# A change to a kernel

A Trainium2 kernel in raw Bass. Each change is traced through the code before it is run; then its result is given, and at the end why.

## The inputs

From the reference program:

~~~python
D_MODEL = 2048
BATCH = 1
SEQ = 256
DEPTH = 2
DEC_BATCH = 8
DEC_SEQ = 4
PAST_LEN = 1024
PAGE_SIZE = 128
D_A = D_MODEL // 2
A_GROUPS = 8
A_CHUNK = 128
B_HEADS = 8
B_HEAD_DIM = (D_MODEL // 2) // B_HEADS
D_B = B_HEADS * B_HEAD_DIM
MOBA_BLOCK = 256
MOBA_TOPK = 3
Q_BLOCK = 128
D_C = D_MODEL
CONV_W = 31
N_AB = (DEPTH + 1) // 2
N_CONV = DEPTH // 2
EPS = 1e-6
NEG = -1e30
kernel_name = 'hybrid_chunkmlp_moba_conformer_decode_step'
_drawn_inputs = setup_inputs
def setup_inputs(seed: int = 0) -> dict:
    key = jax.random.key(seed)
    ks = jax.random.split(key, 32)
    f = jnp.float32
    n_pages = PAST_LEN // PAGE_SIZE
    n_phys = (DEC_BATCH * n_pages * 5) // 4
    nrm = lambda k, s, sc: jax.random.normal(k, s, f) * sc
    d_ab_in = 3 * D_A + 4 * D_B
    perm = jax.random.permutation(ks[5], n_phys)[:DEC_BATCH * n_pages]
    return {
        'x_prompt': nrm(ks[0], (BATCH, SEQ, D_MODEL), 1.0),
        'x_sample': nrm(ks[1], (DEC_BATCH, DEC_SEQ, D_MODEL), 1.0),
        'cache_b_k': nrm(ks[2], (N_AB, n_phys, PAGE_SIZE, B_HEADS, B_HEAD_DIM), 1.0),
        'cache_b_v': nrm(ks[3], (N_AB, n_phys, PAGE_SIZE, B_HEADS, B_HEAD_DIM), 1.0),
        'state_c_conv': nrm(ks[4], (N_CONV, DEC_BATCH, CONV_W - 1, D_C), 0.5),
        'page_table': perm.reshape(DEC_BATCH, n_pages).astype(jnp.int32),
        'c_prompt': nrm(ks[6], (BATCH, D_MODEL), 1.0),
        'c_sample': nrm(ks[7], (DEC_BATCH, D_MODEL), 1.0),
        'ada_w': nrm(ks[8], (DEPTH, D_MODEL, 3 * D_MODEL), 0.5 * D_MODEL ** -0.5),
        'ada_b': nrm(ks[9], (DEPTH, 3 * D_MODEL), 0.01),
        'norm_g': 1.0 + nrm(ks[10], (DEPTH, D_MODEL), 0.05),
        'ab_w_in': nrm(ks[11], (N_AB, D_MODEL, d_ab_in), D_MODEL ** -0.5),
        'a_ln_g': 1.0 + nrm(ks[12], (N_AB, D_A), 0.05),
        'a_ln_b': nrm(ks[13], (N_AB, D_A), 0.05),
        'a_ws': nrm(ks[14], (N_AB, A_GROUPS, A_CHUNK, A_CHUNK), A_CHUNK ** -0.5),
        'a_bs': 1.0 + nrm(ks[15], (N_AB, A_GROUPS, A_CHUNK), 0.1),
        'ab_w_out': nrm(ks[16], (N_AB, D_A + D_B, D_MODEL), (D_A + D_B) ** -0.5),
        'c_w_in': nrm(ks[17], (N_CONV, D_MODEL, 3 * D_C), D_MODEL ** -0.5),
        'c_conv_w': nrm(ks[18], (N_CONV, CONV_W, D_C), CONV_W ** -0.5),
        'c_conv_b': nrm(ks[19], (N_CONV, D_C), 0.01),
        'c_ln_g': 1.0 + nrm(ks[20], (N_CONV, D_C), 0.05),
        'c_ln_b': nrm(ks[21], (N_CONV, D_C), 0.05),
        'c_w_out': nrm(ks[22], (N_CONV, D_C, D_MODEL), D_C ** -0.5),
        'final_norm_g': 1.0 + nrm(ks[23], (D_MODEL,), 0.05),
    }
def setup_inputs(seed=0):
    import zlib
    import numpy as np
    out = dict(_drawn_inputs(seed))
    spreads = {}
    factors = {'ada_b': 3.653, 'a_bs': 5.728, 'c_conv_b': 8.0, 'c_ln_g': 8.0, 'c_ln_b': 8.0}
    for name, (base, spread) in spreads.items():
        noise = np.random.default_rng([zlib.crc32(name.encode()), seed]).standard_normal(out[name].shape)
        drawn = base * np.exp(spread * noise) if base else spread * noise
        out[name] = __import__('jax').numpy.asarray(drawn.astype(out[name].dtype))
    for name, factor in factors.items():
        out[name] = (out[name] * factor).astype(out[name].dtype)
    return out
~~~

## The kernel

This version passes the check below. Parts that the changes do not touch are left out, as marked.

~~~python
from contextlib import ExitStack
import concourse.bass as bass
from concourse import mybir
F32 = mybir.dt.float32
F32R = mybir.dt.float32r
I32 = mybir.dt.int32
ACT = mybir.ActivationFunctionType
ALU = mybir.AluOpType
AX = mybir.AxisListType
P = 128
D = 2048
KC = D // P
SEQ = 256
NS, DS = 8, 4
SR0 = SEQ
R = SEQ + NS * DS
HEADS, HD = 8, 128
# ... lines 18 to 23 left out
CW = 31
HALO = CW - 1
NC9 = 1 + NS
EPS = 1e-6
NEG = -1e30
QSCALE = HD ** -0.5
SLOPES = [2.0 ** (-8.0 * (h + 1) / HEADS) for h in range(HEADS)]
PAIRS_QKV, PAIRS_REST, PAIRS_OUT, PAIRS_AB, PAIRS_Z = 12, 16, 8, 16, 8
P_AB = PAIRS_QKV + PAIRS_REST + PAIRS_OUT
# ... lines 33 to 39 stand in the diff
def trunk(nc, x_prompt, x_sample, cache_k, cache_v, state_conv, page_table, c_prompt, c_sample, ada_w, ada_b,
          norm_g, ab_w_in, a_ln_g, a_ln_b, a_ws, a_bs, ab_w_out, c_w_in, c_conv_w, c_conv_b, c_ln_g, c_ln_b,
          c_w_out, final_norm_g, y_prompt, y_sample, k_prompt, v_prompt, k_sample, v_sample, a_v_sample,
          conv_prompt, conv_sample):
    ada_v = ada_w.rearrange("l (k p) n -> l p k n", p=P)
    win_v = ab_w_in[0].rearrange("(k p) n -> p k n", p=P)
# ... lines 46 to 50 left out
    xp_v = x_prompt[0]
    xs_v = x_sample.rearrange("s i d -> (s i) d")
# ... lines 53 to 59 left out
    with ExitStack() as ctx:
        def sb(name, shape, dt=F32):
            return ctx.enter_context(nc.sbuf_tensor(name, shape, dt))
        def sem(name):
            return ctx.enter_context(nc.semaphore(name))
        XT = sb("XT", [P, KC, R])
        HH = sb("HH", [P, KC, R], F32R)
        HL = sb("HL", [P, KC, R], F32R)
        NACT = 56 * R
        ACTS = sb("ACTS", [P, NACT])
        WRAW = sb("WRAW", [P, 4, 4, 256])
        WHI = sb("WHI", [P, 4, 4, 256], F32R)
        WLO = sb("WLO", [P, 4, 4, 256], F32R)
        XR = sb("XR", [P, 4, 2048])
        CT = sb("CT", [P, KC, 32])
        ADA = sb("ADA", [P, 48, NC9])
        VT = sb("VT", [P, 208])
        IDENT = sb("IDENT", [P, P])
        ONES = sb("ONES", [P, P])
        SCR = sb("SCR", [P, 3 * R])
        CWT = sb("CWT", [P, KC, CW])
        RT = sb("RT", [P, 4])
        PS = ctx.enter_context(nc.psum_tensor("PS", [P, 8, 512], F32))
        ACC = [0, 1, 2, 3]
# ... lines 84 to 90 stand in the diff
        V_ALNG, V_ALNB = VT[:, 32:40], VT[:, 40:48]
        V_CB, V_CLNG, V_CLNB = VT[:, 48:64], VT[:, 64:80], VT[:, 80:96]
        V_FIN = VT[:, 96:112]
        V_ADAB = VT[:, 112:208]
        def A(lo, n, parts=P):
            return ACTS[0:parts, lo:lo + n]
        def chunks(first, n):
            return A(first * R, n * R).rearrange("p (c r) -> p c r", r=R)
        Q, K, V = chunks(0, 8), chunks(8, 8), chunks(16, 8)
        U, VA = chunks(32, 8), chunks(40, 8)
        KSM = A(15744, 160)
# ... lines 102 to 106 left out
        QROW, SLROW, SLOFF = KSM[:, 90:91], KSM[:, 91:92], KSM[:, 92:96]
        OMASK = KSM[:, 96:160].rearrange("p (b n) -> p b n", b=2)
# ... lines 109 to 117 stand in the diff
        ROWSEED = A(13824, P)
# ... lines 119 to 142 left out
        GP = SEQ + HALO + NS * EXPOS
        GLU = A(0, KC * GP).rearrange("p (c n) -> p c n", n=GP)
        Y = HF
        STROW = [GLU[0:120, :, HALO + P * t:HALO + P * t + P] for t in range(2)]
        EX = A(HOFF + KC * R, EXPOS * TAPROWS).rearrange("p (o l) -> p o l", l=TAPROWS)
# ... lines 148 to 154 stand in the diff
        s_setup_pe = sem("setup_transposed")
        s_setup_cp = sem("setup_copied")
        s_silu, s_crow = sem("cond_silu"), sem("cond_loaded")
# ... lines 158 to 164 left out
            "final_by_dve", "y_stored"))
# ... lines 166 to 175 stand in the diff
        s_act, s_dve, s_pool = sem("act_chain"), sem("dve_chain"), sem("pool_chain")
        s_stat, s_root = sem("statistic_ready"), sem("root_ready")
        s_rowt, s_rowc, s_rowc2 = sem("kv_rows_turned"), sem("kv_rows_copied"), sem("kv_rows_out")
        s_qs = sem("q_scaled")
# ... lines 180 to 203 left out
        xt_tr, xt_cp, acc_part = sem("x_turned"), sem("x_copied"), sem("partial_sums_taken")
        x_sq, x_diag, x_rb, s_sc = sem("x_row_squares"), sem("x_factors_spread"), sem("x_factors_summed"), sem("scale_ready")
        s_cw, s_cwt = sem("conv_weights_loaded"), sem("conv_weights_turned")
        s_xn = sem("x_times_factor")
# ... lines 208 to 215 left out
        def link(eng, who, ins):
            chain_n[who] += 1
            ins.then_inc(chain_sem[who], 1)
            eng.wait_ge(chain_sem[who], chain_n[who])
        def bc(ap, shape):
            return ap.to_broadcast(shape)
        def part(ap):
            return ap.rearrange("p c (s i) -> p c s i", i=DS)
        def store(eng, dst, src):
# ... lines 225 to 232 stand in the diff
                return win_v, 4 * (i % 4), 256 * col
# ... lines 234 to 243 stand in the diff
                act.wait_ge(w_used, i - 3)
            act.activation(WHI[:, i % 4], WRAW[:, i % 4], ACT.Copy).then_inc(w_hi, 1)
        def lo(eng, i):
            c = i % 4
            eng.wait_ge(w_hi, i + 1)
            eng.tensor_tensor(WLO[:, c], WRAW[:, c], WHI[:, c].bitcast(F32), ALU.subtract).then_inc(w_lo[c], 1)
        def product(pe, i, kk, n, k, banks, start, stop, read=None):
            c, out = i % 4, PS[:, banks[n], 0:R]
            whi, wlo = WHI[:, c, kk, n * P:(n + 1) * P], WLO[:, c, kk, n * P:(n + 1) * P]
            first = pe.matmul(out, whi, HH[:, k, :], start=start, stop=False)
            if read is not None:
                first.then_inc(read, 1)
            pe.matmul(out, whi, HL[:, k, :], start=False, stop=False)
            return pe.matmul(out, wlo, HH[:, k, :], start=False, stop=stop)
# ... lines 258 to 264 stand in the diff
                pe.wait_ge(w_lo[i % 4], i // 4 + 1)
            last = product(pe, i, kk, g % 2, 4 * c + kk, bank_pair(job), c == 0 and kk == 0, c == 3 and kk == 3, read)
            if g == 7:
                last.then_inc(w_used, 1)
        def rest_chunk(pe, n):
            for g in range(8):
                rest_part(pe, n, g)
# ... lines 272 to 278 stand in the diff
                pe.wait_ge(s_hl, KC + k + 1)
                for n in range(2):
                    last = product(pe, i, kk, n, k, bank_pair(q), h == 0 and kk == 0, h == 1 and kk == 3)
            last.then_inc(w_used, 1)
            if block is not None:
                ada_sum(pe, 16 + block, block, M1)
        def load_pair(sp, p, w_v, col):
            for c in range(4):
                sp.wait_ge(w_lo[c], p)
                sp.dma_start(WRAW[:, c], w_v[:, 4 * c:4 * c + 4, col:col + 256]).then_inc(w_raw[c], 16)
# ... lines 289 to 294 left out
        def products(pe, p, parity, inputs, turn=None):
            pe.wait_ge(acc_free, JO + p - 1)
            for c in range(4):
# ... lines 298 to 303 left out
                last.then_inc(w_used, 1)
                if c == 1 and turn is not None:
                    final_turn(pe, turn)
        def need(x, c):
            return 32 * min(x, 16) + 64 * max(0, min(x, 32) - 16) + 32 * max(0, x - 32)
# ... lines 309 to 315 stand in the diff
                             ada_v[layer, :, k:k + 2, col:col + 512]).then_inc(x_rdy[c], 16)
        def load_ada4(sp, x, a):
            for c in range(4):
                load_ada(sp, x, a, c)
        def ada_quarter(pe, x, a, bank, c):
            if a and c == 0:
                pe.wait_ge(ada_done, a)
            pe.wait_ge(x_rdy[c], need(x + 1, c))
            for kk in range(4):
                src = XR[:, c, kk * 512:(kk + 1) * 512].rearrange("p (m j b) -> p j m b", m=4, j=4)
                for j in range(4):
                    dst = PS[32 * j:32 * j + 32, bank, 0:P].rearrange("p (m b) -> p m b", m=4)
                    last = pe.matmul(dst, CT[:, 4 * c + kk, :], src[:, j],
                                     start=c == 0 and kk == 0, stop=c == 3 and kk == 3)
            last.then_inc(x_used[c], 1)
        def ada_sum(pe, x, a, bank, between=None):
            for c in range(4):
                ada_quarter(pe, x, a, bank, c)
# ... lines 334 to 376 stand in the diff
            link(dve, "dve", dve.tensor_tensor(sc, sc, bc(V_NORM[:, 16 * layer:16 * layer + 16].unsqueeze(2), [P, 16, NC9]), ALU.mult))
        def add_gated(dve, used, parity, n, seq):
            dve.wait_ge(w_used, used)
# ... lines 380 to 390 left out
            dve.tensor_tensor(xs, acc, xs, ALU.add).then_inc(s_res, 1)
            dve.wait_ge(s_res, seq + 1)
            dve.sem_inc(acc_free, 1)
        def root(act, n):
            act.wait_ge(s_stat, n)
            act.activation(RB, RB, ACT.Sqrt).then_inc(s_root, 1)
        def lo_part(dve, src, k, dst, count):
# ... lines 398 to 409 stand in the diff
                            (a_ln_b.rearrange("l (k p) -> (l k) p", p=P), 8),
                            (c_conv_b.rearrange("l (k p) -> (l k) p", p=P), 16),
# ... lines 412 to 441 stand in the diff
                pe.wait_ge(xt_cp, k - 3)
            for t, rows in ((0, P), (1, P), (2, NS * DS)):
# ... lines 444 to 522 stand in the diff
                link(dve, "dve", dve.tensor_scalar(OTMP[:, b, :], IOTA4, QROW, None, ALU.is_le))
            link(dve, "dve", dve.tensor_tensor(OTMP, OTMP, OMASK, ALU.mult))
            link(dve, "dve", dve.tensor_scalar(OTMP, OTMP, -NEG, NEG, ALU.mult, ALU.add))
            for n in range(NBLK):
                dve.tensor_scalar(SLOFF[:, n:n + 1], SLROW, float(BLOCK * n), None, ALU.mult)
# ... lines 528 to 551 stand in the diff
            pool.affine_select(out=IDENT[:], in_=IDENT[:], compare_op=ALU.not_equal, fill=1.0, base=0,
                               pattern=[[-1, P]], channel_multiplier=1).then_inc(s_ident, 1)
            pool.memset(ONES[:], 1.0).then_inc(s_ident, 1)
            pool.memset(RT[:, 3:4], EPS)
            pool.memset(RT[:, 0:3], 1.0).then_inc(s_ident, 1)
# ... lines 557 to 569 left out
                    last = pool.memset(OMASK[32 * j:32 * j + 32, b, DS * s:DS * s + DS], 1.0)
# ... lines 571 to 576 stand in the diff
                                         allow_small_or_imprecise_dtypes=True))
            pool.affine_select(out=PMASK[:, 0:P], in_=PMASK[:, 0:P], compare_op=ALU.is_ge, fill=-1e33, base=0,
                               pattern=[[-1, P]], channel_multiplier=1)
# ... lines 580 to 653 stand in the diff
# ... lines 654 to 656 left out
        def row_fill(pe, f):
            t, rt, half = FILLS[f]
            rows = P if rt < 2 else NS * DS
# ... lines 660 to 715 left out
        def prompt_out(pe, g):
# ... lines 717 to 724 left out
            pe.matmul(PS[:, M3, P:2 * P], v0, pt[:, P:2 * P], start=True, stop=False)
# ... lines 726 to 740 stand in the diff
            pe.wait_ge(ada_done, 12)
# ... lines 742 to 801 left out
        def prompt_take(dve, g):
            dve.wait_ge(s_po, g + 1)
            dve.tensor_copy(Q[:, g, 0:SEQ], PS[:, M3, 0:SEQ]).then_inc(s_pf, 1)
        def prompt_dve(dve):
            row_copy(dve, 7).then_inc(s_rowc2, 1)
# ... lines 807 to 816 stand in the diff
# ... lines 817 to 899 left out
        def k_pe(pe):
# ... lines 901 to 930 left out
# ... lines 931 to 937 stand in the diff
            act.wait_ge(zt_rdy, x + 1)
            act.sem_inc(acc_free, 1)
# ... lines 940 to 960 left out
        def row_exp(act, b):
            act.wait_ge(s_max, b + 1)
            act.activation(SROW, SROW, ACT.Exp, bias=NMAX, accum_out=ZSUM).then_inc(s_exp, 1)
        def k_act(act):
            act.wait_ge(s_kv, 16 * 5)
            act.wait_ge(s_po, HEADS)
            for u in range(8):
                for c in range(4):
                    k_save(act, u, c, 0)
                    if c % 2 == 0:
                        hi(act, 67 + 2 * u + c // 2)
# ... lines 972 to 978 stand in the diff
# ... lines 979 to 1163 left out
                    last.then_inc(g_vt, 1)
# ... lines 1165 to 1171 stand in the diff
            act.wait_ge(w_used, 109 + k // 4)
            act.wait_ge(zt_use, 5 + k // 2)
            act.activation(HH[:, k, :], VA[:, k, :], ACT.Copy).then_inc(s_hh, 1)
# ... lines 1175 to 1212 left out
        def mix_samples(dve):
# ... lines 1214 to 1216 left out
            for s in range(DS):
# ... lines 1218 to 1222 left out
                if s:
                    link(dve, "dve", dve.tensor_tensor(MIXS[:, :, :, s:], MIXS[:, :, :, s:], MIXT[:, :, :, s:], ALU.add))
# ... lines 1225 to 1231 stand in the diff
            va = VA[:, 2 * x:2 * x + 2, :]
# ... lines 1233 to 1433 left out
        def norm1_act(act):
# ... lines 1435 to 1446 left out
            act.wait_ge(w_used, 4 * P_AB)
            for k in range(KC):
                if k == 2:
                    state_copy(act, 5)
                if k == 4:
                    hi(act, 4 * P_AB + 2)
                    state_copy(act, 6)
                    state_copy(act, 7)
                if k == 8:
                    hi(act, 4 * P_AB + 3)
                act.wait_ge(s_hf, 4 + (k + 1 if k < 4 else k // 4 + 4))
                act.activation(HH[:, k, :], HF[:, k, :], ACT.Identity, bias=ADA[:, k, 0:1]).then_inc(s_hh, 1)
        def norm1_dve(dve):
            rb = PS[:, M2, 0:R]
            dve.wait_ge(s_root, 3)
            dve.reciprocal(rb, RB).then_inc(s_stat, 1)
            dve.wait_ge(s_stat, 3)
            def samples(q):
                hs = HF[:, 4 * q:4 * q + 4, SR0:R]
# ... lines 1466 to 1792 left out
        def out1_dve(dve):
# ... lines 1794 to 1817 left out
            dst, src, rows, rt = row_view(9)
            dve.tensor_scalar(dst, src, RT[:, 0:1], None, ALU.mult).then_inc(f_end0, 1)
            dve.tensor_scalar(YROW[2][:, 0:1536], YROW[2][:, 0:1536], RT[0:NS * DS, 2:3], None, ALU.mult)
            dst, src, rows, rt = row_view(11)
            dve.tensor_scalar(dst, src, RT[0:rows, 2:3], None, ALU.mult).then_inc(f_end0, 1)
        def out1_pool(pool):
# ... lines 1824 to 1827 left out
            for s in range(NS):
# ... lines 1829 to 1844 stand in the diff
# ... lines 1845 to 1976 left out
~~~

## The check

Each version is built for the chip and then run in the instruction-level simulator with its race detector on. The run must end, and the outputs must be finite and agree with the reference within bounds. A version can fail by a data race, a semaphore race, a deadlock, NaN or inf, wrong values, a read of memory that it has not written, or a refusal by the build. The simulator fills memory that was never written with NaN and refuses most reads of bytes that still belong to an earlier tile. The race detector takes semaphore waits and drains, with what follows from them, as order. Queue order serves between TensorE's matmuls and transposes, except in the row-tile case below; on another engine it does not order a compute instruction's write after an earlier compute instruction's read, whatever the distance. It also counts as data races, when nothing orders them, two engines on one PSUM bank and 32-partition quadrant, reads included; two matmuls from different row tiles of one tiling mode into one bank and quadrant; and two Pool instructions in which different Q7 cores both read or both write the same 16 partitions, the cores being counted from each operand's start partition. A wait on an engine's compute instruction covers its earlier compute instructions. Most reads of SBUF or PSUM bytes last written under another tensor's name are refused, padding included.

## Change 1, to the kernel above

~~~diff
--- before.py
+++ after.py
@@ -33,7 +33,9 @@
 P_Z = P_AB + PAIRS_AB
 P_OUT1 = P_Z + PAIRS_Z
 NQKV = 4 * PAIRS_QKV
-JO = NQKV + 16 + 16 - P_AB
+NPART = 2 * NQKV
+JO = NPART + 16 + 16 - P_AB
+QKV_ORDER = (4, 5, 6, 7, 0, 1, 2, 3, 8, 9, 10, 11)
 X_AB, A_AB = 36, 20
 TAPROWS = 72
 EXPOS = HALO + DS
@@ -84,7 +86,6 @@
         M0, M1, M2, M3 = 4, 5, 6, 7
         RB = SCR[:, 0:R]
         SQ = [SCR[:, R:2 * R], SCR[:, 2 * R:3 * R]]
-        ADAS = SCR[:, R:R + 512]
         ADAT = SCR[:, R:R + P]
         RZ = RT[:, 0:2]
         V_NORM = VT[:, 0:32]
@@ -109,9 +110,9 @@
         PST = A(15904, 16)
         PTAB = A(16064, 64, 1).bitcast(I32)
         XROW = [A(0, D), A(2048, D), A(4096, D, 32)]
-        CROW = A(6144, D, 32)
+        CONDS, CONDP = A(7424, P), A(7552, P, KC)
         VROWS1, VROWS2 = A(8192, P, 112), A(8320, P, 96)
-        CWROW = A(4608, CW * P, KC)
+        CWROW = A(6912, 512, 124).rearrange("p (t c) -> p t c", t=4)
         HOFF = KC * (SEQ + HALO + NS * EXPOS)
         HF = A(HOFF, KC * R).rearrange("p (c r) -> p c r", r=R)
         DIAG = A(13536, R)
@@ -148,7 +149,7 @@
         Z = XR[:].rearrange("p a n -> p (a n)")[:, 0:KC * R].rearrange("p (c r) -> p c r", r=R)
         YROW = [A(HOFF, D), A(HOFF + D, D), A(HOFF + 2 * D, D, 32)]
         s_rows = [sem(f"rows_loaded{t}") for t in range(3)]
-        s_cz = sem("crow_zeroed")
+        s_cz = sem("cond_zeroed")
         s_vec = sem("vectors_loaded")
         s_ptab = sem("page_table_loaded")
         s_ident = sem("identity_built")
@@ -166,10 +167,10 @@
         w_raw = [sem(f"w_raw{c}") for c in range(4)]
         w_lo = [sem(f"w_lo{c}") for c in range(4)]
         w_hi, w_used = sem("w_hi"), sem("w_used")
-        acc_free = sem("acc_free")
+        acc_free, s_half = sem("acc_free"), sem("half_chunk_done")
         x_rdy = [sem(f"x_rdy{c}") for c in range(4)]
         x_used = [sem(f"x_used{c}") for c in range(4)]
-        ada_cp, ada_tr, ada_part, ada_done = sem("ada_copied"), sem("ada_turned"), sem("ada_reduced"), sem("ada_done")
+        ada_tr, ada_done = sem("ada_turned"), sem("ada_done")
         s_sq, s_sqmm, va_sum = sem("squares_ready"), sem("squares_summed"), sem("va_chunks_added")
         s_pen = sem("penalty_added")
         s_hf, s_hh, s_hl = sem("rows_normalised"), sem("input_hi"), sem("input_lo")
@@ -225,8 +226,6 @@
             eng.dma_start(dst, src).then_inc(s_out, 16)
             OUTS[0] += 1
         def w_src(i):
-            if i < 48:
-                return win_v, 4 * (i // 12), 256 * (12 + i % 12)
             if i < 112:
                 r = (i - 48) // 4
                 col = (4 + r, 24 + r - 4, r - 8, 8 + r - 12)[r // 4]
@@ -234,10 +233,17 @@
             x, h = (i - 112) // 2 % 8, (i - 112) % 2
             return wout_v, 8 * ((i - 112) // 16) + 4 * h, 256 * x
         def w_load(sp, i):
-            c, (view, k, col) = i % 4, w_src(i)
+            c = i % 4
             if i >= 4:
                 sp.wait_ge(w_lo[c], i // 4)
-            sp.dma_start(WRAW[:, c], view[:, k:k + 4, col:col + 256]).then_inc(w_raw[c], 16)
+            if i < NQKV:
+                k, col = 2 * (i // 6), 256 * (12 + QKV_ORDER[2 * (i % 6)])
+                sp.dma_start(halves(WRAW, c), win_v[:, k:k + 2, col:col + 512]).then_inc(w_raw[c], 16)
+            else:
+                view, k, col = w_src(i)
+                sp.dma_start(WRAW[:, c], view[:, k:k + 4, col:col + 256]).then_inc(w_raw[c], 16)
+        def halves(w, c):
+            return w[:, c].rearrange("p k n -> p (k n)").rearrange("p (k n) -> p k n", k=2)
         def hi(act, i):
             act.wait_ge(w_raw[i % 4], 16 * (i // 4) + 16)
             if i >= 4:
@@ -258,7 +264,7 @@
         def bank_pair(job):
             return ACC[0:2] if job % 2 == 0 else ACC[2:4]
         def rest_part(pe, n, g, read=None):
-            i, job, c, kk = 48 + n, 48 + n // 4, n % 4, g // 2
+            i, job, c, kk = 48 + n, NPART + n // 4, n % 4, g // 2
             if g == 0:
                 if c == 0:
                     pe.wait_ge(acc_free, job - 1)
@@ -272,7 +278,7 @@
         def out_chunk(pe, y, block=None):
             i, q, h = 112 + y, y // 2, y % 2
             if h == 0:
-                pe.wait_ge(acc_free, 64 + q - 1)
+                pe.wait_ge(acc_free, NPART + 16 + q - 1)
             pe.wait_ge(w_lo[i % 4], i // 4 + 1)
             for kk in range(4):
                 k = 8 * (q // 8) + 4 * h + kk
@@ -309,7 +315,13 @@
         def load_ada(sp, x, a, c):
             if x:
                 sp.wait_ge(x_used[c], x)
-            layer, col = (0, 512 * (a // 2 + 4 * (a % 2))) if a < 8 else (0, 512 * a) if a < 12 else (1, 512 * (a - 12))
+            if a < 8:
+                for part_of in range(2):
+                    col = D * part_of + 256 * a
+                    sp.dma_start(XR[:, c, :].rearrange("p (k n) -> p k n", k=4)[:, :, 256 * part_of:256 * part_of + 256],
+                                 ada_v[0, :, 4 * c:4 * c + 4, col:col + 256]).then_inc(x_rdy[c], 16)
+                return
+            layer, col = (0, 512 * a) if a < 12 else (1, 512 * (a - 12))
             for half in range(2):
                 k = 4 * c + 2 * half
                 sp.dma_start(XR[:, c, half * 1024:(half + 1) * 1024].rearrange("p (k n) -> p k n", k=2),
@@ -334,43 +346,19 @@
                 if between is not None:
                     between(c)
         def ada_home(dve, x, a, bank):
-            b, layer = (a // 2 + 4 * (a % 2), 0) if a < 8 else (a, 0) if a < 12 else (a - 12, 1)
             dve.wait_ge(x_used[3], x + 1)
             dve.transpose(ADAT, PS[:, bank, 0:P]).then_inc(ada_tr, 1)
             dve.wait_ge(ada_tr, a + 1)
+            if a < 8:
+                dst, bias = (t.rearrange("p (t c) r -> p t c r", t=2)[:, :, 2 * a:2 * a + 2] for t in
+                             (ADA[:, 0:32, :], bc(V_ADAB[:, 0:32].unsqueeze(2), [P, 32, NC9])))
+                src = ADAT.rearrange("p (t c r) -> p t c r", t=2, c=2)[:, :, :, 0:NC9]
+                dve.tensor_tensor(dst, src, bias, ALU.add).then_inc(ada_done, 1)
+                return
+            b, layer = (a, 0) if a < 12 else (a - 12, 1)
             bias = V_ADAB[:, 48 * layer + 4 * b:48 * layer + 4 * b + 4]
             dve.tensor_tensor(ADA[:, 4 * b:4 * b + 4, :], ADAT.rearrange("p (m r) -> p m r", m=4)[:, :, 0:NC9],
                               bc(bias.unsqueeze(2), [P, 4, NC9]), ALU.add).then_inc(ada_done, 1)
-        def first_sum(pe, x, a, bank, between=None):
-            if a:
-                pe.wait_ge(ada_done, a)
-            for c in range(4):
-                pe.wait_ge(x_rdy[c], need(x + 1, c))
-                for kk in range(4):
-                    last = pe.matmul(PS[32 * kk:32 * kk + 32, bank, :], CT[:, 4 * c + kk, :],
-                                     XR[:, c, kk * 512:(kk + 1) * 512], start=c == 0, stop=c == 3)
-                last.then_inc(x_used[c], 1)
-                if between is not None:
-                    between(c)
-        def first_copy(act, x, a, bank):
-            act.wait_ge(x_used[3], x + 1)
-            if a:
-                act.wait_ge(ada_tr, a)
-            act.activation(ADAS, PS[:, bank, :], ACT.Copy).then_inc(ada_cp, 1)
-        def first_turn(pe, a):
-            pe.wait_ge(ada_cp, a + 1)
-            for m in range(4):
-                last = pe.transpose(PS[:, M1, m * P:(m + 1) * P], ADAS[:, m * P:(m + 1) * P], IDENT[:])
-            last.then_inc(ada_tr, 1)
-        def first_home(dve, a):
-            b = 4 * a
-            dve.wait_ge(ada_tr, a + 1)
-            dst = ADA[:, 4 * b:4 * b + 4, :]
-            src = PS[:, M1, :].rearrange("p (m j r) -> p m r j", m=4, j=4)[:, :, 0:NC9, :]
-            dve.tensor_reduce(dst, src, AX.X, ALU.add).then_inc(ada_part, 1)
-            dve.wait_ge(ada_part, a + 1)
-            bias = V_ADAB[:, 4 * b:4 * b + 4]
-            dve.tensor_tensor(dst, dst, bc(bias.unsqueeze(2), [P, 4, NC9]), ALU.add).then_inc(ada_done, 1)
         def scale_times_gain(dve, layer):
             sc = ADA[:, 16:32, :]
             link(dve, "dve", dve.tensor_scalar(sc, sc, 1.0, None, ALU.add))
@@ -398,12 +386,25 @@
             dve.wait_ge(s_hh, count + 1)
             dve.tensor_tensor(HL[:, dst, :], src[:, k, :], HH[:, dst, :].bitcast(F32), ALU.subtract).then_inc(s_hl, 1)
         def start_act(act):
-            act.wait_ge(s_cz, 1)
-            act.dma_start(CROW[0:1, :], c_prompt).then_inc(s_crow, 16)
-            act.dma_start(CROW[1:NC9, :], c_sample).then_inc(s_crow, 16)
-            act.dma_start(XROW[0], xp_v[0:P]).then_inc(s_rows[0], 16)
-            act.dma_start(XROW[1], xp_v[P:2 * P]).then_inc(s_rows[1], 16)
-            act.dma_start(XROW[2], xs_v).then_inc(s_rows[2], 16)
+            act.dma_start(CONDS, c_sample.rearrange("s (k p) -> (s k) p", p=P)).then_inc(s_crow, 16)
+            act.dma_start(CONDP, c_prompt.rearrange("s (k p) -> (s k) p", p=P)).then_inc(s_crow, 16)
+            act.wait_ge(s_ident, 2)
+            act.activation(SCR[:, 0:1], ONES[:, 0:1], ACT.Silu)
+            act.wait_ge(s_crow, 32)
+            act.activation(CONDS, CONDS, ACT.Silu)
+            act.activation(CONDP, CONDP, ACT.Silu).then_inc(s_silu, 1)
+            act.wait_ge(s_ident, 3)
+            for t, rows in ((0, P), (1, P), (2, NS * DS)):
+                act.wait_ge(s_rows[t], 16)
+                if t == 2:
+                    act.wait_ge(x_sq, 1)
+                act.activation(XSQ[t], XROW[t], ACT.Square, accum_out=RT[0:rows, t:t + 1]).then_inc(x_sq, 1)
+            hi(act, 0)
+            act.wait_ge(s_stat, 1)
+            act.activation(RT[:, 0:3], RT[:, 0:3], ACT.Sqrt).then_inc(s_root, 1)
+            modulate(act, 0)
+            hi(act, 1)
+        def small_loads(sp):
             at = 0
             for t, rows in ((norm_g.rearrange("l (k p) -> (l k) p", p=P), 32),
                             (a_ln_g.rearrange("l (k p) -> (l k) p", p=P), 8),
@@ -412,30 +413,12 @@
                             (c_ln_g.rearrange("l (k p) -> (l k) p", p=P), 16),
                             (c_ln_b.rearrange("l (k p) -> (l k) p", p=P), 16),
                             (final_norm_g.rearrange("(k p) -> k p", p=P), 16)):
-                act.dma_start(VROWS1[at:at + rows, :], t).then_inc(s_vec, 16)
+                sp.dma_start(VROWS1[at:at + rows, :], t).then_inc(s_vec, 16)
                 at += rows
-            act.dma_start(VROWS2, ada_b.rearrange("l (k p) -> (l k) p", p=P)).then_inc(s_vec, 16)
-            act.dma_start(PTAB, page_table.rearrange("(a s) t -> a (s t)", a=1)).then_inc(s_ptab, 16)
-            act.wait_ge(s_crow, 32)
-            act.activation(CROW, CROW, ACT.Silu).then_inc(s_silu, 1)
-            act.wait_ge(s_ident, 3)
-            for t, rows in ((0, P), (1, P), (2, NS * DS)):
-                act.wait_ge(s_rows[t], 16)
-                if t == 2:
-                    act.wait_ge(x_sq, 1)
-                act.activation(XSQ[t], XROW[t], ACT.Square, accum_out=RT[0:rows, t:t + 1]).then_inc(x_sq, 1)
-            act.wait_ge(s_stat, 1)
-            act.activation(RT[:, 0:3], RT[:, 0:3], ACT.Sqrt).then_inc(s_root, 1)
-            first_copy(act, 0, 0, M0)
-            hi(act, 0)
-            act.wait_ge(xt_tr, KC)
-            act.wait_ge(s_setup_pe, 2)
-            act.dma_start(CWROW.rearrange("k (w p) -> k w p", p=P),
-                          c_conv_w[0].rearrange("w (k p) -> k w p", p=P)).then_inc(s_cw, 16)
-            first_copy(act, 1, 1, M0)
-            modulate4(act, 0)
-            for i in range(1, 4):
-                hi(act, i)
+            sp.dma_start(VROWS2, ada_b.rearrange("l (k p) -> (l k) p", p=P)).then_inc(s_vec, 16)
+            sp.dma_start(CWROW, c_conv_w[0].rearrange("w (k p) -> (w k) p", p=P).rearrange("(t r) p -> r t p", t=4)
+                         ).then_inc(s_cw, 16)
+            sp.dma_start(PTAB, page_table.rearrange("(a s) t -> a (s t)", a=1)).then_inc(s_ptab, 16)
         XSQ = [A(HOFF, D), A(HOFF + D, D), A(HOFF, D, NS * DS)]
         def x_turn(pe, k):
             if k >= 4:
@@ -444,79 +427,90 @@
                 last = pe.transpose(PS[:, ACC[k % 4], t * P:t * P + rows], XROW[t][:, k * P:(k + 1) * P],
                                     IDENT[0:rows, 0:rows])
             last.then_inc(xt_tr, 1)
+        def keep_warm(pe, bank, count):
+            for _ in range(count):
+                pe.matmul(PS[:, bank, 0:P], ONES[:], ONES[:], start=True, stop=True)
         def start_pe(pe):
-            pe.wait_ge(s_ident, 3)
+            pe.wait_ge(s_ident, 2)
+            keep_warm(pe, M1, 12)
             pe.wait_ge(s_silu, 1)
-            for k in range(KC):
-                last = pe.transpose(PS[:, M3, k * 32:(k + 1) * 32], CROW[:, k * P:(k + 1) * P], IDENT[0:32, 0:32])
-            last.then_inc(s_setup_pe, 1)
+            pe.transpose(PS[:, M3, 0:P], CONDS, IDENT[:])
+            pe.transpose(PS[:, M3, P:P + KC], CONDP, IDENT[0:KC, 0:KC]).then_inc(s_setup_pe, 1)
+            keep_warm(pe, M1, 16)
+            for t in range(3):
+                pe.wait_ge(s_rows[t], 16)
+            for k in range(8):
+                x_turn(pe, k)
             pe.wait_ge(s_setup_cp, 1)
-            def between(c):
-                if c == 2:
-                    for t in range(3):
-                        pe.wait_ge(s_rows[t], 16)
-                    for k in range(4):
-                        x_turn(pe, k)
-            first_sum(pe, 0, 0, M0, between)
-            for k in range(4, 8):
+            ada_quarter(pe, 0, 0, M0, 0)
+            for k in range(8, 13):
+                x_turn(pe, k)
+            ada_quarter(pe, 0, 0, M0, 1)
+            for k in range(13, KC):
                 x_turn(pe, k)
             pe.wait_ge(s_vec, 8 * 16)
             pe.transpose(PS[:, M2, 0:112], VROWS1, IDENT[0:112, 0:112])
             pe.transpose(PS[:, M2, 112:208], VROWS2, IDENT[0:96, 0:96]).then_inc(s_setup_pe, 1)
-            for k in range(8, KC):
-                x_turn(pe, k)
-            first_turn(pe, 0)
             pe.wait_ge(s_consts, 1)
-            pe.wait_ge(s_setup_cp, 2)
-            pe.transpose(PS[:, M2, 0:P], ROWSEED, IDENT[:]).then_inc(s_setup_pe, 1)
+            pe.transpose(PS[:, M2, 256:384], ROWSEED, IDENT[:]).then_inc(s_setup_pe, 1)
             pe.wait_ge(x_diag, 1)
             for t, rows in ((0, P), (1, P), (2, NS * DS)):
                 last = pe.matmul(PS[:, M3, t * P:t * P + rows], ONES[0:rows, :], DIAG[0:rows, t * P:t * P + rows],
                                  start=True, stop=True)
             last.then_inc(x_rb, 1)
-            first_sum(pe, 1, 1, M0)
-            first_turn(pe, 1)
+            ada_quarter(pe, 0, 0, M0, 2)
+            pe.wait_ge(s_cw, 16)
+            for t in range(4):
+                last = pe.transpose(PS[:, M1, 124 * t:124 * t + 124], CWROW[:, t, :], IDENT[0:124, 0:124])
+            last.then_inc(s_cwt, 1)
+            ada_quarter(pe, 0, 0, M0, 3)
+            pe.wait_ge(xt_cp, KC)
+            keep_warm(pe, ACC[3], 24)
         def x_copy(dve, k):
             dve.wait_ge(xt_tr, k + 1)
             dve.tensor_copy(XT[:, k, :], PS[:, ACC[k % 4], 0:R]).then_inc(xt_cp, 1)
-        def x_scaled(dve, kg):
-            ks = slice(4 * kg, 4 * kg + 4)
-            dve.tensor_tensor(HF[:, ks, :], XT[:, ks, :], bc(RB.unsqueeze(1), [P, 4, R]), ALU.mult).then_inc(s_xn, 1)
+        def x_scaled(dve, k, n):
+            ks = slice(k, k + n)
+            dve.tensor_tensor(HF[:, ks, :], XT[:, ks, :], bc(RB.unsqueeze(1), [P, n, R]), ALU.mult).then_inc(s_xn, n)
         def start_dve(dve):
-            dve.memset(CROW, 0.0).then_inc(s_cz, 1)
+            dve.memset(CT[:], 0.0).then_inc(s_cz, 1)
             dve.wait_ge(s_setup_pe, 1)
-            dve.tensor_copy(CT[:], PS[:, M3, :].rearrange("p (k c) -> p k c", c=32)).then_inc(s_setup_cp, 1)
-            for k in range(8):
+            dve.wait_ge(s_cz, 1)
+            dve.tensor_copy(CT[:, :, 1:NC9], PS[:, M3, 0:P].rearrange("p (s k) -> p k s", k=KC))
+            dve.tensor_copy(CT[:, :, 0:1], PS[:, M3, P:P + KC].unsqueeze(2)).then_inc(s_setup_cp, 1)
+            for k in range(12):
                 x_copy(dve, k)
-            dve.wait_ge(s_setup_pe, 2)
-            dve.tensor_copy(VT[:], PS[:, M2, 0:208]).then_inc(s_setup_cp, 1)
             dve.wait_ge(x_sq, 3)
             link(dve, "dve", dve.tensor_scalar(RT[:, 0:3], RT[:, 0:3], 1.0 / D, EPS, ALU.mult, ALU.add))
             dve.reciprocal(RT[:, 0:3], RT[:, 0:3]).then_inc(s_stat, 1)
-            for k in range(8, KC):
+            for k in range(12, KC):
                 x_copy(dve, k)
             dve.wait_ge(s_root, 1)
             for t, rows in ((0, P), (1, P), (2, NS * DS)):
                 last = dve.tensor_scalar(DIAG[0:rows, t * P:t * P + rows], IDENT[0:rows, 0:rows], RT[0:rows, t:t + 1], None,
                                          ALU.mult)
             last.then_inc(x_diag, 1)
-            first_home(dve, 0)
             dve.wait_ge(s_setup_pe, 3)
-            dve.tensor_copy(QROW, PS[:, M2, 0:1])
-            link(dve, "dve", dve.tensor_copy(SLROW, PS[:, M2, 32:33]))
+            link(dve, "dve", dve.tensor_copy(VT[:], PS[:, M2, 0:208]))
+            sb1 = V_ADAB[:, 16:32]
+            dve.tensor_scalar(sb1, sb1, 1.0, None, ALU.add).then_inc(s_setup_cp, 1)
             dve.wait_ge(x_rb, 1)
             link(dve, "dve", dve.tensor_copy(RB, PS[:, M3, 0:R]))
             dve.wait_ge(xt_cp, KC)
-            x_scaled(dve, 0)
-            first_home(dve, 1)
-            scale4(dve, 0)
-            for k in range(4):
+            x_scaled(dve, 0, 2)
+            dve.tensor_copy(QROW, PS[:, M2, 256:257])
+            link(dve, "dve", dve.tensor_copy(SLROW, PS[:, M2, 288:289]))
+            dve.wait_ge(s_cwt, 1)
+            dve.tensor_copy(CWT[:], PS[:, M1, 0:KC * CW].rearrange("p (w k) -> p k w", k=KC)).then_inc(s_setup_cp, 1)
+            dve.wait_ge(s_setup_cp, 3)
+            ada_home(dve, 0, 0, M0)
+            scale(dve, 0)
+            lows(dve, 0)
+            lo(dve, 1)
+            x_scaled(dve, 2, 2)
+        def lows(dve, a):
+            for k in (2 * a, 2 * a + 1):
                 lo_part(dve, HF, k, k, k)
-            for i in range(1, 4):
-                lo(dve, i)
-            for kg in range(1, 4):
-                x_scaled(dve, kg)
-            own_mask(dve)
         def own_mask(dve):
             dve.wait_ge(s_consts, 2)
             for b in range(2):
@@ -528,24 +522,23 @@
             for b in range(2):
                 last = dve.scalar_tensor_tensor(OMASK[:, b, :], IOTA4, SLROW, OTMP[:, b, :], ALU.mult, ALU.add)
             last.then_inc(s_setup_cp, 1)
-        def scale4(dve, kg):
-            ks = slice(4 * kg, 4 * kg + 4)
-            sc = ADA[:, 16 + 4 * kg:20 + 4 * kg, :]
-            dve.wait_ge(ada_done, 2 * kg + 2)
-            link(dve, "dve", dve.tensor_scalar(sc, sc, 1.0, None, ALU.add))
-            dve.tensor_tensor(sc, sc, bc(V_NORM[:, ks].unsqueeze(2), [P, 4, NC9]), ALU.mult).then_inc(s_sc, 1)
-            dve.wait_ge(s_sc, kg + 1)
-            dve.wait_ge(s_xn, kg + 1)
+        def scale(dve, a):
+            ks = slice(2 * a, 2 * a + 2)
+            sc = ADA[:, 16 + 2 * a:18 + 2 * a, :]
+            dve.wait_ge(ada_done, a + 1)
+            dve.tensor_tensor(sc, sc, bc(V_NORM[:, ks].unsqueeze(2), [P, 2, NC9]), ALU.mult).then_inc(s_sc, 1)
+            dve.wait_ge(s_sc, a + 1)
+            dve.wait_ge(s_xn, 2 * a + 2)
             hs = part(HF[:, ks, SR0:R])
-            link(dve, "dve", dve.tensor_tensor(hs, hs, bc(sc[:, :, 1:NC9].unsqueeze(3), [P, 4, NS, DS]), ALU.mult))
-            dve.tensor_tensor(hs, hs, bc(ADA[:, ks, 1:NC9].unsqueeze(3), [P, 4, NS, DS]), ALU.add).then_inc(s_hf, 1)
-        def modulate4(act, kg):
-            act.wait_ge(s_sc, kg + 1)
-            act.wait_ge(s_xn, kg + 1)
-            for k in range(4 * kg, 4 * kg + 4):
+            link(dve, "dve", dve.tensor_tensor(hs, hs, bc(sc[:, :, 1:NC9].unsqueeze(3), [P, 2, NS, DS]), ALU.mult))
+            dve.tensor_tensor(hs, hs, bc(ADA[:, ks, 1:NC9].unsqueeze(3), [P, 2, NS, DS]), ALU.add).then_inc(s_hf, 1)
+        def modulate(act, a):
+            act.wait_ge(s_sc, a + 1)
+            act.wait_ge(s_xn, 2 * a + 2)
+            for k in (2 * a, 2 * a + 1):
                 link(act, "act", act.activation(HF[:, k, 0:SEQ], HF[:, k, 0:SEQ], ACT.Identity,
                                                 bias=ADA[:, k, 0:1], scale=ADA[:, 16 + k, 0:1]))
-                act.wait_ge(s_hf, kg + 1)
+                act.wait_ge(s_hf, a + 1)
                 act.activation(HH[:, k, :], HF[:, k, :], ACT.Copy).then_inc(s_hh, 1)
         def start_pool(pool):
             link(pool, "pool", pool.memset(IDENT[:], 0.0))
@@ -571,6 +564,8 @@
             link(pool, "pool", last)
             pool.sem_inc(s_consts, 1)
             lo(pool, 0)
+            for i in range(6, NQKV):
+                lo(pool, i)
             pool.wait_ge(s_hl, KC)
             pool.iota(PMASK[:, 0:P], [[1, P]], base=0, channel_multiplier=-1, allow_small_or_imprecise_dtypes=True)
             link(pool, "pool", pool.iota(PMASK[:, P:384], [[1, 2 * P]], base=-P, channel_multiplier=-1,
@@ -580,74 +575,91 @@
             pool.affine_select(out=PMASK[:, P:384], in_=PMASK[:, P:384], compare_op=ALU.is_ge, fill=-1e33, base=P,
                                pattern=[[-1, 2 * P]], channel_multiplier=1).then_inc(s_pm, 1)
         PART_SETS = [ACC[0:2], ACC[2:4], [M2, M3]]
-        SUM_AT = {3: 2, 8: 3, 13: 4, 19: 5, 25: 6, 31: 7, 37: 8, 41: 9, 45: 10}
-        def part_set(i):
-            return PART_SETS[i % 3 if i < NQKV - PAIRS_QKV else i % 2]
+        SUM_AT = {4: 1, 9: 2, 14: 3, 19: 4, 24: 5, 29: 6, 34: 7, 38: 8, 42: 9, 46: 10}
+        SINGLE = NPART - PAIRS_QKV
+        def part_set(q):
+            return PART_SETS[q % 3 if q < SINGLE else q % 2]
         def part_products(pe, i):
-            kg, j = i // PAIRS_QKV, i % PAIRS_QKV
-            if i >= 3:
-                pe.wait_ge(acc_free, i - 2 if i < NQKV - PAIRS_QKV + 2 else i - 1)
-            pe.wait_ge(w_lo[i % 4], i // 4 + 1)
-            for kk in range(4):
-                if j == 0:
-                    pe.wait_ge(s_hl, 4 * kg + kk + 1)
-                for n in range(2):
-                    last = product(pe, i, kk, n, 4 * kg + kk, part_set(i), kk == 0, kk == 3)
-            last.then_inc(w_used, 1)
+            g, c = i // 6, i % 4
+            whi, wlo = halves(WHI, c), halves(WLO, c)
+            pe.wait_ge(w_lo[c], i // 4 + 1)
+            for pair in range(2):
+                q = 2 * i + pair
+                if q >= 3:
+                    pe.wait_ge(acc_free, q - 2 if q < SINGLE + 2 else q - 1)
+                for kk in range(2):
+                    k = 2 * g + kk
+                    if i % 6 == 0:
+                        pe.wait_ge(s_hl, k + 1)
+                    for n in range(2):
+                        out = PS[:, part_set(q)[n], 0:R]
+                        at = slice((2 * pair + n) * P, (2 * pair + n + 1) * P)
+                        pe.matmul(out, whi[:, kk, at], HH[:, k, :], start=kk == 0, stop=False)
+                        pe.matmul(out, whi[:, kk, at], HL[:, k, :], start=False, stop=False)
+                        last = pe.matmul(out, wlo[:, kk, at], HH[:, k, :], start=False, stop=kk == 1)
+                last.then_inc((s_half, w_used)[pair], 1)
             if i in SUM_AT:
                 ada_sum(pe, SUM_AT[i], SUM_AT[i], M0)
-        def part_out(dve, i):
-            kg, j = i // PAIRS_QKV, i % PAIRS_QKV
-            dve.wait_ge(w_used, i + 1)
-            dst = A(2 * j * R, 2 * R).rearrange("p (c r) -> p c r", r=R)
-            src = PS[:, part_set(i)[0]:part_set(i)[0] + 2, 0:R]
-            if kg == 0:
-                dve.tensor_copy(dst, src).then_inc(acc_free, 1)
-            else:
-                if j < 2:
-                    dve.wait_ge(acc_free, PAIRS_QKV * kg)
-                dve.tensor_tensor(dst, src, dst, ALU.add).then_inc(acc_free, 1)
+        def part_view(q):
+            j = QKV_ORDER[q % PAIRS_QKV]
+            return (A(2 * j * R, 2 * R).rearrange("p (c r) -> p c r", r=R),
+                    PS[:, part_set(q)[0]:part_set(q)[0] + 2, 0:R])
+        def part_first(act, q):
+            act.wait_ge((s_half, w_used)[q % 2], q // 2 + 1)
+            dst, src = part_view(q)
+            act.activation(dst, src, ACT.Copy).then_inc(acc_free, 1)
+        def part_add(dve, q):
+            dve.wait_ge((s_half, w_used)[q % 2], q // 2 + 1)
+            if q % PAIRS_QKV == 0:
+                dve.wait_ge(acc_free, q)
+            dst, src = part_view(q)
+            dve.tensor_tensor(dst, src, dst, ALU.add).then_inc(acc_free, 1)
         def qkv_pe(pe):
             for i in range(NQKV):
                 part_products(pe, i)
-                if i == 4:
-                    pe.wait_ge(s_cw, 16)
-                    pe.wait_ge(acc_free, 3)
-                    for w in range(CW):
-                        last = pe.transpose(PS[:, M3, w * KC:(w + 1) * KC], CWROW[:, w * P:(w + 1) * P], IDENT[0:KC, 0:KC])
-                    last.then_inc(s_cwt, 1)
-                    pe.wait_ge(s_setup_cp, 4)
                 if i >= 45:
-                    pe.wait_ge(acc_free, 44)
+                    pe.wait_ge(acc_free, SINGLE + 4)
                     row_fill(pe, 2 * (i - 45))
                     row_fill(pe, 2 * (i - 45) + 1)
         def qkv_act(act):
             for i in range(NQKV):
-                hi(act, i + 4)
-                if i in (8, 20, 32):
-                    modulate4(act, i // PAIRS_QKV + 1)
+                if i < 6:
+                    part_first(act, 2 * i)
+                    hi(act, i + 2)
+                    part_first(act, 2 * i + 1)
+                if 5 <= i < 8:
+                    hi(act, 2 * i - 2)
+                    hi(act, 2 * i - 1)
+                elif i >= 8:
+                    hi(act, i + 4)
+                if i in SUM_AT and SUM_AT[i] < 8:
+                    modulate(act, SUM_AT[i])
                 if i >= 45:
                     row_copy(act, 2 * (i - 45)).then_inc(s_rowc, 1)
         def qkv_dve(dve):
             for i in range(NQKV):
-                kg, j = i // PAIRS_QKV, i % PAIRS_QKV
-                part_out(dve, i)
-                lo(dve, i + 4)
-                if i == 3:
-                    dve.wait_ge(s_cwt, 1)
-                    dve.tensor_copy(CWT[:], PS[:, M3, 0:KC * CW].rearrange("p (w k) -> p k w", k=KC)).then_inc(s_setup_cp, 1)
-                if i == 8 or i - 1 in SUM_AT and i != 9:
-                    a = SUM_AT[i if i == 8 else i - 1]
+                if i < 4:
+                    lo(dve, i + 2)
+                    if i < 3:
+                        x_scaled(dve, 4 * i + 4, 4)
+                    else:
+                        own_mask(dve)
+                if i >= 6:
+                    part_add(dve, 2 * i)
+                    part_add(dve, 2 * i + 1)
+                if i >= 44:
+                    lo(dve, i + 4)
+                if i in SUM_AT:
+                    a = SUM_AT[i]
                     ada_home(dve, a, a, M0)
-                    if i in (8, 20, 32):
-                        scale4(dve, kg + 1)
-                if kg < 3 and 9 <= j <= 10:
-                    for k in (4 * kg + 2 * j - 14, 4 * kg + 2 * j - 13):
-                        lo_part(dve, HF, k, k, k)
-                if 40 <= i < 44:
-                    q = Q[:, 2 * (i - 40):2 * (i - 40) + 2, :]
-                    dve.wait_ge(acc_free, i - 3)
-                    dve.tensor_scalar(q, q, QSCALE, None, ALU.mult).then_inc(s_qs, 1)
+                    if a < 8:
+                        scale(dve, a)
+                        lows(dve, a)
+                if i == 46:
+                    dve.wait_ge(acc_free, SINGLE + 8)
+                    for j in range(4):
+                        q = Q[:, 2 * j:2 * j + 2, :]
+                        dve.tensor_scalar(q, q, QSCALE, None, ALU.mult).then_inc(s_qs, 1)
                 if i >= 45:
                     row_copy(dve, 2 * (i - 45) + 1).then_inc(s_rowc2, 1)
         FILLS = [(K, 2, 0), (K, 2, 1), (K, 0, 0), (K, 0, 1), (K, 1, 0), (K, 1, 1),
@@ -726,15 +738,15 @@
             pe.matmul(PS[:, M3, P:2 * P], v1, pt[:, 2 * P:384], start=False, stop=True).then_inc(s_po, 1)
         def prompt_pe(pe):
             rest_chunk(pe, 0)
-            pe.wait_ge(acc_free, 46)
+            pe.wait_ge(acc_free, NPART - 2)
             row_fill(pe, 6)
             row_fill(pe, 7)
             rest_chunk(pe, 1)
             row_fill(pe, 8)
-            pe.wait_ge(acc_free, 48)
+            pe.wait_ge(acc_free, NPART)
             row_fill(pe, 9)
+            rest_chunk(pe, 2)
             ada_sum(pe, 11, 11, M1)
-            rest_chunk(pe, 2)
             row_fill(pe, 10)
             row_fill(pe, 11)
             rest_chunk(pe, 3)
@@ -807,10 +819,10 @@
             lo(dve, 52)
             row_copy(dve, 9).then_inc(s_rowc2, 1)
             lo(dve, 53)
-            ada_home(dve, 11, 11, M1)
             row_copy(dve, 11).then_inc(s_rowc2, 1)
             link(dve, "dve", dve.memset(QM, 0.0))
             mask_q(dve, 1)
+            ada_home(dve, 11, 11, M1)
             lo(dve, 54)
             va_out(dve, 0)
             dve.wait_ge(s_pm, 1)
@@ -931,7 +943,7 @@
             k_scores(pe, 7, 3)
         def silu_zt(act, job, x):
             act.wait_ge(w_used, 48 + 4 * (job - 47))
-            act.wait_ge(acc_free, job)
+            act.wait_ge(acc_free, NQKV + job)
             if x:
                 act.wait_ge(zt_use, x)
             act.activation(ZT, PS[:, bank_pair(job)[0]:bank_pair(job)[0] + 2, 0:R], ACT.Silu).then_inc(zt_rdy, 1)
@@ -972,7 +984,7 @@
                     k_save(act, u, c, 2)
                     if u < 2 and c % 2:
                         x = 2 * u + c // 2
-                        act.wait_ge(acc_free, 49 + x)
+                        act.wait_ge(acc_free, NPART + 1 + x)
                         act.activation(VA[:, 2 * x:2 * x + 2, :], VA[:, 2 * x:2 * x + 2, :], ACT.Gelu_apprx_tanh).then_inc(g_act, 1)
                     if u in (2, 4, 6) and c == 0:
                         silu_zt(act, 51 + u // 2, u // 2 - 1)
@@ -1165,7 +1177,7 @@
         def gelu_u(act, x):
             job = 56 + x
             act.wait_ge(w_used, 48 + 4 * (job - 47))
-            act.wait_ge(acc_free, job)
+            act.wait_ge(acc_free, NQKV + job)
             act.activation(U[:, 2 * x:2 * x + 2, :], PS[:, bank_pair(job)[0]:bank_pair(job)[0] + 2, 0:R],
                            ACT.Gelu_apprx_tanh).then_inc(acc_free, 1)
         def ya_hi(act, k):
@@ -1225,7 +1237,7 @@
             link(dve, "dve", dve.tensor_tensor(vs, MIXS, bc(BSB[:, :, 0:DS].unsqueeze(2), [P, GC, NS, DS]), ALU.add))
         def times_u(dve, x):
             va = VA[:, 2 * x:2 * x + 2, :]
-            dve.wait_ge(acc_free, 57 + x)
+            dve.wait_ge(acc_free, NPART + 9 + x)
             dve.wait_ge(g_mr, 4)
             link(dve, "dve", dve.tensor_tensor(va, va, U[:, 2 * x:2 * x + 2, :], ALU.mult))
         def times_za(dve, x):
@@ -1829,16 +1841,25 @@
                 store(pool, conv_sample[0, s, HALO - DS:HALO, :], CPROW[HALO + DS * s:HALO + DS * s + DS])
         @block.sync
         def _(sp):
+            sp.dma_start(XROW[0], xp_v[0:P]).then_inc(s_rows[0], 16)
+            sp.dma_start(XROW[1], xp_v[P:2 * P]).then_inc(s_rows[1], 16)
+            sp.dma_start(XROW[2], xs_v).then_inc(s_rows[2], 16)
+            small_loads(sp)
+            w_load(sp, 0)
             load_ada4(sp, 0, 0)
-            w_load(sp, 0)
-            load_ada4(sp, 1, 1)
-            i = 1
-            for a, upto in ((2, 5), (3, 11), (4, 16), (5, 21), (6, 27), (7, 33), (8, 39), (9, 45), (10, 49), (11, 53),
+            w_load(sp, 1)
+            w_load(sp, 2)
+            i = 3
+            for a, upto in ((1, 3), (2, 9), (3, 14), (4, 19), (5, 24), (6, 29), (7, 34), (8, 39), (9, 43), (10, 47), (11, 51),
                             (12, 57), (13, 60), (14, 63), (15, 66)):
                 while i < upto:
                     w_load(sp, i)
                     i += 1
-                load_ada4(sp, a, a)
+                for c in range(4):
+                    load_ada(sp, a, a, c)
+                    if a < 11 and c < 3:
+                        w_load(sp, i)
+                        i += 1
             for i in range(66, 69):
                 w_load(sp, i)
             sp.wait_ge(s_ptab, 16)
~~~

### Trace

1. The diff, in order.
 - Constants: NPART = 96, JO = 92, QKV_ORDER.
 - ADAS goes; CROW becomes CONDS/CONDP; CWROW moves to column 6912.
 - Semaphores: s_half is new; ada_cp and ada_part go.
 - `w_load`/`halves`: the first 48 weight tiles become 2 k-chunks by 512 columns.
 - `rest_part`, `out_chunk`: acc_free thresholds.
 - `load_ada`, `ada_home`: shift and scale of two chunks per job; the first_* path goes.
 - Start code on ACT, PE and DVE: loads move to SP, keep_warm, CT built by copies.
 - `scale`, `modulate`, `lows` work per two chunks.
 - Pool takes `lo` 6..47.
 - `part_products`, `part_first`, `part_add` and the qkv loops are new; later acc_free thresholds and the SP load order change.

2. Layout. Q, K, V end at 24*288 = 6912. CWROW is 6912..7424, CONDS 7424..7552, CONDP 7552..7680, VROWS 8192..8448, and HF starts at 8928. XROW ends at 6144 and lies under Q/K/V. ACT's first write there waits for s_half, which follows the PE transposes of XROW; ACT's own Square reads lie behind x_sq, s_stat and the s_stat wait. No overlap is left unordered.

3. CT. Is every column written? `dve.memset(CT[:], 0.0)` with s_cz waited, then columns 1..8 come from `(s k)` and column 0 from CONDP. CONDS rows are s*16+k, so `"p (s k) -> p k s"` matches. PE waits for s_setup_cp 1 before reading CT. Closed.

4. Modulation. For a < 8, XR holds 256 shift and 256 scale columns per k; ADAT's m = 0,1 are shift chunks 2a, 2a+1 and m = 2,3 scale. The destination `(t c)` with t=2 matches. The removed `+1` is now put into `V_ADAB[:, 16:32]`, done before the wait on s_setup_cp 3 (CT, sb1, CWT: three increments). x_rdy still gains 32 per job. Closed.

5. PSUM at the start. Job q=2 writes M2/M3 with no acc_free wait. Are the DVE reads of VT, RB and QROW finished? PE first waits `s_hl` 1 and 2, posted by `lows(dve, 0)`, behind all those reads on DVE. ACC[0:4] is covered by `pe.wait_ge(xt_cp, KC)`, and M1's CWT read precedes the same s_hl. Closed.

6. Accumulator slots. q < 84 uses q % 3 and waits acc_free q-2, so job q-3 is out. q = 84, 85 wait 82 and 83; their sets were last used by 81 and 82. q = 86 waits 85, so job 84 is out. ACT posts the first 12, and `part_add(12)` waits for 12 before DVE posts more. q % 12 = 2(i % 6)+pair, so the destination matches the loaded columns. Closed.

7. Thresholds after qkv: 96+16+16 = 128 jobs; JO+36-1 = 127; silu_zt job 52 is new job 100, and `NQKV + job` gives 100. These agree. Other uses in left-out lines are not judged.

8. The order of `hi`, run by hand. start_act issues hi(0) and hi(1). In qkv_act:
 - i=0..5 issue `hi(act, i + 2)`: 2, 3, 4, 5, 6, 7.
 - `if 5 <= i < 8:` issues 2i-2 and 2i-1: i=5 gives 8, 9; i=6 gives 10, 11; i=7 gives 12, 13.
 - `elif i >= 8: hi(act, i + 4)`: i=8 gives 12, i=9 gives 13, i=10 gives 14, and i=47 gives 51.
 Indices 12 and 13 are issued twice. The end at 51 agrees with `lo(dve, 52)` in prompt_dve, so the tail count is the intended one and the duplication is in the middle.

9. Does a wait make the second hi(12) harmless? It waits `w_raw[0]` ≥ 64, already met, and `w_used` ≥ 9, already met by the first hi(12). The intervening hi(13) waits `w_used` ≥ 10, that is, product 9. None of these covers lo(12) or product 12. The second one therefore writes WHI[:, 0] again.

10. Who reads WHI[:, 0] then? Pool's `lo(pool, 12)` waits w_hi ≥ 13, met by the first hi(12), and reads WHI[:, 0] and WRAW[:, 0]. PE's product 12 waits `w_lo[0]` ≥ 4 and reads WHI[:, 0]. Neither read is ordered before ACT's second write, since ACT waits on nothing posted by them. On WRAW the reload is loose too: `w_load(sp, 16)` waits `w_lo[0]` ≥ 4, that is lo(12), and may write WRAW[:, 0] while the second hi(12) reads it.

11. Does the count worsen it? After the repeats, w_hi is two ahead. `lo(14)` waits w_hi ≥ 15, which the second hi(12) already supplies, although hi(14) comes only at i=10. Pool then reads WHI[:, 2] before or while hi(14) writes it. The same holds for later `lo` calls. The low part would subtract a stale high part, but the unordered access stands first.

12. Could a hang come before that point? hi(9) at i=5 needs w_used 6: product 5 needs lo(5), on DVE at i=3, after hi(5). hi(13) needs product 9, which needs lo(9) on Pool after hi(9), and acc_free 17 from DVE. For i=6 the s_hl values 3 and 4 come from `lows(1)` after the sum at i=4. modulate(1) sits at i=4 on ACT after hi(6), and its s_sc comes from DVE without any need of a later hi. ACT therefore reaches i=8.

13. Weighing. The start, the banks, the accumulators and the thresholds close. The second hi(12) and hi(13) write WHI slots with no order against Pool's and PE's reads, on every schedule, and the shifted w_hi count leaves later `lo` reads unordered with their producers. Wrong values may follow, but the race detector should meet the WHI accesses first. The forecast is a data race in SBUF on WHI.

Verdict before the run: it fails with a data race (chance of passing: 4 in 100).

### Result

The version failed with a data race.

~~~text
RaceCondition: Single-core race (core 0)
WRITE(WHI) without proper synchronization with prior op READ(WHI) which is Pool instruction #38, but this WRITE is only synchronized with Pool instructions through #35.
Prior Instruction I-18679 :  PL TensorTensor wait:S[w_hi]>=13 out=[dt.float32r@WLO_set:[[4096, 128], [1, 1024]]] in=[dt.float32@WRAW_set:[[4096, 128], [1, 1024]], dt.float32@WHI_set:[[4096, 128], [1, 1024]]] op=AluOpType.subtract  update:S[w_lo0]++1
Current Instruction I-14239 : ACT Activation wait:S[w_used]>=9 out=[dt.float32r@WHI_set:[[4096, 128], [1, 1024]]] in=[dt.float32@WRAW_set:[[4096, 128], [1, 1024]], 0, 1, 0] func=ActivationFunctionType.Copy  update:S[w_hi]++1
~~~

## Trying a fix

Steps 8 to 10 found it: the WRITE(WHI) at w_used>=9 is the repeated hi(12), and the Pool READ(WHI) at w_hi>=13 is lo(12). Indices 12 and 13 must be issued once, so the doubled calls end after i=6, where they reach 11.

~~~diff
--- before.py
+++ after.py
@@ -628,5 +628,5 @@
                     hi(act, i + 2)
                     part_first(act, 2 * i + 1)
-                if 5 <= i < 8:
+                if 5 <= i < 7:
                     hi(act, 2 * i - 2)
                     hi(act, 2 * i - 1)
~~~

ACT now issues 2 to 7, then 8, 9 at i=5, 10, 11 at i=6, nothing extra at i=7, and 12 to 51 from i=8. Each index occurs once, so w_hi again means the matching tile and w_used guards each slot. hi(12) waits for product 8, which needs only tiles up to 8 and sums that DVE can add, so no cycle appears. The risk is a later fault hidden by this race, in row fills or left-out lines. Chance of passing: 77 in 100.

The patched version failed with a data race.

~~~text
RaceCondition: Single-core race (core 0)
WRITE(ACTS) without proper synchronization with prior op READ(ACTS) which is Activation instruction #370, but this WRITE is only synchronized with Activation instructions through #364.
Prior Instruction I-15138 : ACT Activation wait:S[rows_normalised]>=5 out=[dt.float32r@HH_set:[[4608, 128], [1, 288]]] in=[dt.float32@ACTS_set+8928:[[16128, 128], [1, 288]], dt.float32@ADA_set:[[432, 128], [1, 1]], 1, 0] func=ActivationFunctionType.Identity  update:S[input_hi]++1
Current Instruction I-17301 : DVE TensorTensor wait:S[statistic_ready]>=3 out=[dt.float32@ACTS_set+9184:[[16128, 128], [288, 4], [1, 32]]] in=[dt.float32@ACTS_set+9184:[[16128, 128], [288, 4], [1, 32]], dt.float32@PS_set+3328:[[4096, 128], [0, 4], [1, 32]]] op=AluOpType.mult  update:S[dve_chain]++1
~~~

### A second try, on top of the first

The first fault is gone; one that it hid now shows. ACT's read of ACTS+8928 is chunk 0 of HF in `norm1_act`, waiting for s_hf, named rows_normalised, at 4 + 1 = 5. DVE writes ACTS+9184, the sample columns of chunks 0 to 3. The 4 was the number of layer 0 posts, one for each `scale4`. The change's `scale` posts in each of eight jobs, so 5 is met inside layer 0 and ACT reads before layer 1 has scaled its rows. A repair can restore four layer 0 posts or raise the base to 8. Giving even jobs their own semaphore restores the old total, so printed and left-out waits on s_hf, if any, keep their meaning; `modulate` waits by parity.

~~~diff
--- before.py
+++ after.py
@@ -172,4 +172,5 @@
         x_used = [sem(f"x_used{c}") for c in range(4)]
         ada_tr, ada_done = sem("ada_turned"), sem("ada_done")
+        s_mod = sem("even_job_modulated")
         s_sq, s_sqmm, va_sum = sem("squares_ready"), sem("squares_summed"), sem("va_chunks_added")
         s_pen = sem("penalty_added")
@@ -532,5 +533,5 @@
             hs = part(HF[:, ks, SR0:R])
             link(dve, "dve", dve.tensor_tensor(hs, hs, bc(sc[:, :, 1:NC9].unsqueeze(3), [P, 2, NS, DS]), ALU.mult))
-            dve.tensor_tensor(hs, hs, bc(ADA[:, ks, 1:NC9].unsqueeze(3), [P, 2, NS, DS]), ALU.add).then_inc(s_hf, 1)
+            dve.tensor_tensor(hs, hs, bc(ADA[:, ks, 1:NC9].unsqueeze(3), [P, 2, NS, DS]), ALU.add).then_inc((s_mod, s_hf)[a % 2], 1)
         def modulate(act, a):
             act.wait_ge(s_sc, a + 1)
@@ -539,5 +540,5 @@
                 link(act, "act", act.activation(HF[:, k, 0:SEQ], HF[:, k, 0:SEQ], ACT.Identity,
                                                 bias=ADA[:, k, 0:1], scale=ADA[:, 16 + k, 0:1]))
-                act.wait_ge(s_hf, a + 1)
+                act.wait_ge((s_mod, s_hf)[a % 2], a // 2 + 1)
                 act.activation(HH[:, k, :], HF[:, k, :], ACT.Copy).then_inc(s_hh, 1)
         def start_pool(pool):
~~~

Jobs 1, 3, 5 and 7 post s_hf four times, so 5 is again layer 1's first post. Jobs 0, 2, 4 and 6 post s_mod, and the wait for a // 2 + 1 selects exactly the post of job a, so each HH copy still follows its sample rows. Two semaphores left and one came with the change, so one more fits. Another stale count in a left-out line remains the main risk. Chance of passing: 85 in 100.

The patched version passed the check.

The patched version passed; it was not run on a chip. Both tries cure: each tile is converted once, and `norm1_act` again waits for layer 1's rows. No order beyond what is needed is added and no part of the change is given up; trip 7 now converts nothing. The second try only guesses that left-out waits on `s_hf` may exist. The posts of `s_hf` in `norm1_dve` are also left out, so that the fifth post is layer 1's first rests on the kernel before the change and on the last run, both of which pass. Raising the printed 4 to 8 was another place.

## Why change 1 failed

The rule that decides both faults is the check's: another engine's earlier read must be ordered before a write by waits or drains, with what follows from them. A wait for a count gives that order only if the count cannot be reached before the post that is meant.

Before the change `hi(act, i + 4)` on every trip issued each tile once, and its `w_used` wait covered product i, which itself waited for `lo` of tile i. A second call for a tile waits for nothing newer.

For the second fault, `s_hf` is one running count over both layers, so a threshold in layer 1 contains layer 0's total. Four `scale4` posts made `4 + (k + 1 ...)` mean the first post of layer 1. Eight posts made the same line true for k up to 3 before that layer began, so ACT could read HF while DVE was still to multiply its sample rows.

A chip is exposed too. The Trainium skill's architecture page calls unsynchronised access a real hazard. The repeated copy can read WRAW after tile 16 is loaded, the surplus in `w_hi` lets `lo` of tile 14 run before its high part exists, and the early `s_hf` lets HH take rows not yet normalised. Which bytes would be wrong is not run.

The trace in hindsight. The forecast was right. Step 8 decided it by running the tile indices across the two branches, and steps 9 and 10 found the missing order.

Step 13 is false in "the thresholds close": the printed `act.wait_ge(s_hf, 4 + (...` in `norm1_act` was not traced against the posts of `scale`. The first try's run then stopped with a race there.

Step 7 left uses in unprinted lines unjudged. The change's own run tests nothing later than its race; the first try's run went past it into `norm1_dve`, which agrees with step 12 that no hang comes before trip 8, and the patched version ran to the end.

To carry over. When a change makes a loop run ahead and then return to its steady formula, list the indices issued on both sides of the join: each should appear once, because a repeat whose waits cover nothing newer can rewrite a slot that is still being read, and it shifts the counting semaphore. When it changes how often a semaphore is posted, recount every later threshold on that semaphore.
